# A change to a kernel

A Trainium2 kernel in raw Bass. Each change is traced through the code before it is run; then its result is given, and at the end why.

## The inputs

From the reference program:

~~~python
D_MODEL = 1024
BATCH = 1
SEQ = 256
DEPTH = 2
GRID_W = 64
Q_BLOCK = 128
HEAD_DIM = 64
ROPE_THETA = 10000.0
EPS = 1e-6
NEG_INF = -1e30
A_HEADS = 8
A_KV_HEADS = 2
B_HEADS = 8
B_BRANCHES = ((128, 1), (512, 4), (2048, 16))
NUM_BUCKETS = 32
REL_MAX_DISTANCE = 1024
C_HEADS = 16
C_Q_RANK = 256
C_KV_RANK = 128
C_NOPE_DIM = 64
C_ROPE_DIM = 32
C_V_DIM = 64
D_FF = 4 * D_MODEL
A_Q_W = A_HEADS * HEAD_DIM
A_KV_W = A_KV_HEADS * HEAD_DIM
B_W = B_HEADS * HEAD_DIM
AB_IN_W = A_Q_W + 2 * A_KV_W + 3 * B_W
AB_OUT_IN = A_Q_W + B_W
C_DOWN_W = C_Q_RANK + C_KV_RANK + C_ROPE_DIM
C_QK_DIM = C_NOPE_DIM + C_ROPE_DIM
C_OUT_IN = C_HEADS * C_V_DIM
N_EVEN = (DEPTH + 1) // 2
N_ODD = DEPTH // 2
N_MIXERS = 4
RMS_EPS = 1e-6
D_FF_2 = ((8 * D_MODEL // 3 + 255) // 256) * 256
DA_HEAD_DIM = 64
DA_HEADS = D_MODEL // (2 * DA_HEAD_DIM)
DA_QBLOCK = 128
RT_HEADS = 4
RT_KEY_DIM = D_MODEL // RT_HEADS
RT_VAL_DIM = 2 * RT_KEY_DIM
RT_CHUNK = 128
SG_WIDTH = 3 * D_MODEL
SG_GROUPS = 8
def setup_inputs(seed=0):
    out = dict(first_inputs(seed))
    for name, value in second_inputs(seed + 1).items():
        if name != "x":
            out[name + "_2"] = value
    return out
def setup_inputs(seed=0):
    import zlib
    import numpy as np
    out = dict(_drawn_inputs(seed))
    spreads = {}
    factors = {'norm_mix_g': 4.603,
     'a_q_norm_g': 8.0,
     'a_k_norm_g': 8.0,
     'c_q_norm_g': 8.0,
     'c_kv_norm_g': 4.633,
     'ffn1_norm_2': 3.913,
     'ffn2_norm_2': 5.488,
     'da_q_gain_2': 7.313,
     'da_k_gain_2': 7.709,
     'da_subln_2': 10.739,
     'rt_subln_2': 58.045}
    for name, (base, spread) in spreads.items():
        noise = np.random.default_rng([zlib.crc32(name.encode()), seed]).standard_normal(out[name].shape)
        drawn = base * np.exp(spread * noise) if base else spread * noise
        out[name] = __import__('jax').numpy.asarray(drawn.astype(out[name].dtype))
    for name, factor in factors.items():
        out[name] = (out[name] * factor).astype(out[name].dtype)
    return out
~~~

## The kernel

This version passes the check below. Parts that the changes do not touch are left out, as marked.

~~~python
from contextlib import ExitStack
import math
import numpy as np
import concourse.bass as bass
from concourse import mybir
F32 = mybir.dt.float32
F32R = mybir.dt.float32r
BF16 = mybir.dt.bfloat16
ALU = mybir.AluOpType
ACT = mybir.ActivationFunctionType
AX_X = mybir.AxisListType.X
P = 128
T = 256
TB = T // P
D = 1024
KC = D // P
SLAB = 2048
IN_W = SLAB // KC
OUT_K = SLAB // D
RAW = 6
SPLIT = 3
EPS = 1e-6
WARM = 12
FINAL_Q = 4
HD = 64
A_HEADS, B_HEADS, C_HEADS, DA_HEADS, RT_HEADS = 8, 8, 16, 8, 4
C_NOPE, C_ROPE, C_RANK = 64, 32, 256
C_QK = C_NOPE + C_ROPE
RT_DV = 512
D_FF = 4096
D_FF2 = 2816
NB = 32
BRANCHES = ((128, 1), (512, 4), (2048, 16))
LAM_INIT = 0.8 - 0.6 * math.exp(0.0)
REL = 512
WIN = 384
MLP_G = D_FF // IN_W
SWI_G = D_FF2 // IN_W
STAGES = [
# ... lines 40 to 44 left out
FIRST = {}
# ... lines 46 to 49 left out
SLABS = _n
FED = {}
# ... lines 52 to 56 left out
C_ID, C_ONES, C_BLK, C_ROTA, C_ROTC, C_FLIP = (k * P for k in range(6))
C_HOT = 6 * P
C_CNT = C_HOT + REL
C_TAB = C_CNT + REL
C_DEC = C_TAB + 4 * T + TB * T
C_ALL = C_DEC + RT_HEADS * TB * T
G_AQ, G_AK, G_CQ, G_CKV, G_DQ, G_DK, G_SUB, G_RT = 0, 1, 2, 4, 5, 6, 7, 8
G_ALL = G_RT + RT_HEADS * RT_DV // P
def after(static, i, step):
    return static if i is None else i * step + static
def program(nc, weights, x, gains, columns, consts, rel_bias, lam, scratch, out):
    with ExitStack() as ctx:
        def sb(name, shape, dt=F32):
            return ctx.enter_context(nc.sbuf_tensor(name, shape, dt))
        def sem(name):
            return ctx.enter_context(nc.semaphore(name))
        raw = sb("raw", [P, RAW, SLAB])
        whi = sb("whi", [P, SPLIT, SLAB], F32R)
        wlo = sb("wlo", [P, SPLIT, SLAB], F32R)
        h = sb("h", [P, TB, D])
        xn = sb("xn", [P, TB * D])
        xh = sb("xh", [P, KC, T], F32R)
        xl = sb("xl", [P, KC, T], F32R)
        hid = sb("hid", [P, 3, 2 * T])
# ... lines 81 to 88 left out
        eps = sb("eps", [P, 1])
        ssq = sb("ssq", [P, 3])
        table_sb = sb("table_sb", [P, 1])
        half_sum = sb("half_sum", [P, 1])
        std = sb("std", [P, TB])
        rstd = sb("rstd", [P, TB])
        mx = sb("mx", [P, 4, TB])
# ... lines 96 to 100 left out
        ident, ones, blk, rota, rotc = (mats[:, k * P:(k + 1) * P] for k in range(5))
# ... lines 102 to 105 left out
        up = [ctx.enter_context(nc.psum_tensor(f"up{k}", [P, 512], F32)) for k in range(4)]
        accs = ctx.enter_context(nc.psum_tensor("accs", [P, 4, 512], F32))
# ... lines 108 to 110 left out
        slab_used = sem("slab_used")
# ... lines 112 to 126 left out
        xh_ready = sem("xh_ready")
        xl_ready = sem("xl_ready")
        out_stored = sem("out_stored")
        SEMS = {}
        def S(name):
            if name not in SEMS:
                SEMS[name] = sem(name)
            return SEMS[name]
        def W(part, n, k, lo, hi, width=IN_W):
            return part[:, n % SPLIT, k * width + lo:k * width + hi]
        def split_high(act, m, i=None):
            act.wait_ge(raw_loaded[m % RAW], after(16 * (m // RAW + 1), i, 16))
            if m >= SPLIT:
                act.wait_ge(slab_used, after(m - SPLIT + 1, i, RAW))
            nc.scalar.copy(whi[:, m % SPLIT, :], raw[:, m % RAW, :]).then_inc(hi_ready, 1)
        def split_low(dve, m, i=None):
            dve.wait_ge(hi_ready, after(m + 1, i, RAW))
            nc.vector.tensor_tensor(wlo[:, m % SPLIT, :], raw[:, m % RAW, :],
                                    whi[:, m % SPLIT, :].bitcast(F32),
                                    ALU.subtract).then_inc(lo_ready, 1)
        def three(out_ap, sh, sl, mh, ml, first, last):
            nc.tensor.matmul(out_ap, sh, mh, start=first, stop=False)
            nc.tensor.matmul(out_ap, sh, ml, start=False, stop=False)
            return nc.tensor.matmul(out_ap, sl, mh, start=False, stop=last)
        def project_features(n, bank, blocks=(0, 1), middle=None):
            for j in blocks:
                for k in range(KC):
                    if middle and (j, k) == (0, KC // 2):
                        middle()
                    mm = three(bank[:, j * T:(j + 1) * T],
                               W(whi, n, k, j * P, (j + 1) * P), W(wlo, n, k, j * P, (j + 1) * P),
                               xh[:, k, :], xl[:, k, :], k == 0, k == KC - 1)
            return mm
        def project_tokens(n, bank, lo, hi):
            w = hi - lo
            for t in range(TB):
                for k in range(KC):
                    mm = three(bank[:, t * w:(t + 1) * w],
                               xh[:, k, t * P:(t + 1) * P], xl[:, k, t * P:(t + 1) * P],
                               W(whi, n, k, lo, hi), W(wlo, n, k, lo, hi), k == 0, k == KC - 1)
            return mm
        def project_out(n, fh, fl, first=False, last=False, blocks=range(TB), halves=range(2)):
            for t in blocks:
                for k in range(OUT_K):
                    for half in halves:
                        sl = slice(half * 512, half * 512 + 512)
                        mm = three(accs[:, 2 * t + half, :],
                                   fh(k)[:, t * P:(t + 1) * P], fl(k)[:, t * P:(t + 1) * P],
                                   W(whi, n, k, sl.start, sl.stop, D),
                                   W(wlo, n, k, sl.start, sl.stop, D),
                                   first and k == 0, last and k == OUT_K - 1)
            return mm
# ... lines 179 to 196 left out
        def stay_warm(count):
            for _ in range(count):
                nc.tensor.matmul(up[3][:, :], zero[:, 0:P], zero[:, :], start=True, stop=True)
        def first_slabs(pe, n, q):
            turn_block(pe, q, 1)
            pe.wait_ge(lo_ready, n + 1)
            pe.wait_ge(xl_ready, 4 * q + 3)
            project_features(n, up[0], middle=lambda: pe.wait_ge(xl_ready, 4 * q + 4)
                             ).then_inc(slab_used, 1)
            pe.wait_ge(lo_ready, n + 2)
            project_features(n + 1, up[1]).then_inc(slab_used, 1)
        PIECES = ((0, 0, D), (1, 0, D // 2), (1, D // 2, D))
        def tick(r, p):
            if r in (4, 5):
                return 12 + ((1, 3, 4), (2, 5, 6))[r - 4][p]
            return 3 * r + p + 1
        def tick_block(s, t):
            return 9 + 2 * t + (s - 4) if s in (4, 5) else 2 * s + t + 1
        def turn_block(pe, q, t):
            for b in (2 * t, 2 * t + 1):
                pe.wait_ge(xn_ready, 3 * q + (1 if t == 0 else b))
                for c in range(4):
                    f = t * D + (4 * (b % 2) + c) * P
                    mm = nc.tensor.transpose(up[b][:, c * P:(c + 1) * P], xn[:, f:f + P], ident)
                mm.then_inc(turned, 1)
        def square_piece(act, s, p):
            t, lo, hi = PIECES[p]
            act.wait_ge(h_ready, tick(s, p))
            nc.scalar.activation(xn[:, t * D + lo:t * D + hi], h[:, t, lo:hi], ACT.Square,
                                 accum_out=ssq[:, p:p + 1]).then_inc(sum_ready, 1)
        def root_block(act, s, t):
            act.wait_ge(sum_ready, tick(s, 2 * t))
            if t == 1:
                act.wait_ge(half_ready, s + 1)
            nc.scalar.activation(std[:, t:t + 1], ssq[:, 2 * t:2 * t + 1], ACT.Sqrt,
                                 bias=half_sum[:, :] if t else eps[:, :],
                                 scale=1.0 / D).then_inc(std_ready, 1)
        def take_high(act, q, t):
            for b in (2 * t, 2 * t + 1):
                act.wait_ge(turned, 4 * q + b + 1)
                c = 4 * (b % 2)
                nc.scalar.copy(xh[:, c:c + 4, t * P:(t + 1) * P],
                               up[b][:, :].rearrange("p (c n) -> p c n", c=4)).then_inc(xh_ready, 1)
        def norm_scalar(act, q, s, n):
            nc.scalar.activation(table_sb[:, :], eps[:, :], ACT.Sqrt)
            norms = [s - 1, s] if q == FINAL_Q else [s]
            for v in norms:
                square_piece(act, v, 0)
                root_block(act, v, 0)
            square_piece(act, norms[0], 1)
            take_high(act, q, 0)
            for v in norms:
                if v != norms[0]:
                    square_piece(act, v, 1)
# ... lines 251 to 253 left out
            split_high(act, n + 1)
        def scale_block(dve, s, t, dst, factors, done):
            dve.wait_ge(std_ready, tick_block(s, t))
            nc.vector.reciprocal(rstd[:, t:t + 1], std[:, t:t + 1]).then_inc(rstd_ready, 1)
            dve.wait_ge(rstd_ready, tick_block(s, t))
            for block_, lo, hi in PIECES:
                if block_ == t:
                    nc.vector.scalar_tensor_tensor(dst[:, lo:hi], h[:, t, lo:hi], rstd[:, t:t + 1],
                                                   factors[:, lo:hi], ALU.mult, ALU.mult).then_inc(done, 1)
        def half_bias(dve, s):
            dve.wait_ge(sum_ready, tick(s, 1))
            nc.vector.tensor_scalar(half_sum[:, :], ssq[:, 1:2], 1.0 / D, EPS, ALU.mult, ALU.add
                                    ).then_inc(half_ready, 1)
        def take_low(dve, q, t):
            for b in (2 * t, 2 * t + 1):
                dve.wait_ge(xh_ready, 4 * q + b + 1)
                c = 4 * (b % 2)
                nc.vector.tensor_tensor(xl[:, c:c + 4, t * P:(t + 1) * P],
                                        up[b][:, :].rearrange("p (c n) -> p c n", c=4),
                                        xh[:, c:c + 4, t * P:(t + 1) * P].bitcast(F32),
                                        ALU.subtract).then_inc(xl_ready, 1)
        def norm_vector(dve, q, s, n, u=None, factor=1.0):
            def scales(t):
                if q == FINAL_Q:
                    dve.wait_ge(S("final_gain"), 16)
                    scale_block(dve, s - 1, t, h[:, t, :], final_gain, h_ready)
                    if t == 1:
                        half_bias(dve, s)
                dve.wait_ge(gain_loaded, 16 * (q + 1))
                scale_block(dve, s, t, xn[:, t * D:(t + 1) * D], gain[:, :], xn_ready)
            add_piece(dve, u, 0, n, factor)
            split_low(dve, n)
            scales(0)
            add_piece(dve, u, 1, n, factor)
            take_low(dve, q, 0)
            half_bias(dve, s - (q == FINAL_Q))
            add_piece(dve, u, 2, n, factor)
            scales(1)
            take_low(dve, q, 1)
            split_low(dve, n + 1)
        def add_piece(dve, u, p, n, factor):
            if u is None:
                return
            version = u if u < 4 else u + 1
            t, lo, hi = PIECES[p]
            if p == 0:
                dve.wait_ge(h_ready, tick(version, 2))
            if p < 2:
                dve.wait_ge(acc_ready, 2 * u + p + 1)
            else:
                dve.wait_ge(slab_used, n)
            nc.vector.scalar_tensor_tensor(
                h[:, t, lo:hi], accs[:, 2 * t + lo // 512:2 * t + hi // 512, :].rearrange("p a n -> p (a n)"),
                factor, h[:, t, lo:hi], ALU.mult, ALU.add).then_inc(h_ready, 1)
        def zero_sums():
            for b in range(4):
                nc.tensor.matmul(accs[:, b, :], zero[:, 0:P], zero[:, :], start=True, stop=False)
        def feed(name, kind):
# ... lines 312 to 341 left out
            def hidden(g):
                return (lambda k: hidh[:, g % per, k, :]), (lambda k: hidl[:, g % per, k, :])
# ... lines 344 to 359 left out
        def ahead(n, name, kind, left):
            count = 2 * MLP_G if kind == "mlp" else 3 * SWI_G
            return n + 2 < SLABS and n < FIRST[name] + count - left
# ... lines 363 to 400 left out
        PROBS = 4
        def sbank(s):
            return (up[0][:, :], up[1][:, :], accs[:, 3, :])[s % 3]
# ... lines 404 to 406 left out
            def scores(u):
                for m in range(nm_s):
                    s = u * nm_s + m
                    if s >= 3:
                        if a["bias"]:
                            pe.wait_ge(S(nm + "_biased"), s - 2)
                        else:
                            pe.wait_ge(S(nm + "_exp"), TB * (s - 2))
                    for b in range(TB):
                        q, k = a["qk"](u, m)
                        mm = nc.tensor.matmul(sbank(s)[:, b * T:(b + 1) * T],
                                              q[:, b * P:(b + 1) * P], k, start=True, stop=True)
                    mm.then_inc(S(nm + "_scores"), 1)
# ... lines 420 to 447 left out
        def sub_sum(pe, a, c):
            pe.wait_ge(S(a["name"] + "_sq"), c + 1)
            if c >= 1:
                pe.wait_ge(S(a["name"] + "_sub_std"), c)
            nc.tensor.matmul(accs[:, 2, :], ones, hid[:, 2, :],
                             start=True, stop=True).then_inc(S(a["name"] + "_sub_sum"), 1)
# ... lines 454 to 468 left out
            def turned_copy(u):
                act.wait_ge(S(nm + "_turned"), u + 1)
                if u >= 2:
                    act.wait_ge(S(nm + "_o"), u - 1)
                nc.scalar.copy(hid[:, u % 2, :], up[2 + u % 2][:, :]).then_inc(S(nm + "_turned_copy"), 1)
# ... lines 474 to 527 left out
                    nc.vector.tensor_scalar(nmx[:, s % 4, :], mx[:, s % 4, :], -a["scale"], None,
                                            ALU.mult).then_inc(S(nm + "_neg_max"), 1)
# ... lines 530 to 569 left out
        def head_out(u):
            return accs[64 * (u % 2):64 * (u % 2) + 64, (u // 2) % 2, 0:T]
        def area(chunk, n):
            return big[:, chunk * T:(chunk + n) * T].rearrange("p (c n) -> p c n", n=T)
# ... lines 574 to 578 left out
        def half(u):
            return slice(64 * (u % 2), 64 * (u % 2) + 64)
        def bias_b(u, dst, src, done):
            for b in range(TB):
                ins = nc.vector.tensor_tensor(dst[:, b * T:(b + 1) * T], src[:, b * T:(b + 1) * T],
                                              toep[:, u, (1 - b) * P:(1 - b) * P + T], ALU.add)
            ins.then_inc(done, 1)
        def bias_da(u, dst, src, done):
            slope = 2.0 ** (-8.0 * (u + 1) / DA_HEADS)
            nc.vector.scalar_tensor_tensor(dst, dist, slope * 8.0, src[:, :], ALU.mult,
                                           ALU.add).then_inc(done, 1)
# ... lines 590 to 609 left out
        sq2, rs2, qn2, t2 = (xn[:, k * 512:(k + 1) * 512] for k in range(4))
        n_ab = FIRST["ab_in"]
        AB_PLAIN = [1, 3, 5, 6, 7, 8]
        def width(j):
            return 2 * T if j < 2 else T
        def ab_tensor(pe):
            first_slabs(pe, n_ab, 0)
            for s in range(1, 9):
                n = n_ab + s
                pe.wait_ge(lo_ready, n + 1)
                if s >= 4:
                    if s % 2 == 0:
                        pe.wait_ge(S("ab_normed"), (s - 4) // 2 + 1)
                    else:
                        pe.wait_ge(S("ab_plain"), AB_PLAIN.index(s - 4) + 1)
                    if s == 8:
                        pe.wait_ge(S("ab_v"), 1)
                bank = up[s % 4]
                if s == 4:
                    project_features(n, bank, (0,))
                    for t in range(TB):
                        for k in range(KC):
                            mm = three(bank[:, T + t * P:T + (t + 1) * P],
                                       xh[:, k, t * P:(t + 1) * P], xl[:, k, t * P:(t + 1) * P],
                                       W(whi, n, k, P, 2 * P), W(wlo, n, k, P, 2 * P),
                                       k == 0, k == KC - 1)
                elif s >= 7:
                    mm = project_tokens(n, bank, 0, IN_W)
                elif s >= 2:
                    mm = project_features(n, bank)
                if s >= 2:
                    mm.then_inc(slab_used, 1)
                j, w = (s - 1) // 2, width((s - 1) // 2)
                if s in (1, 3, 5):
                    pe.wait_ge(S("ab_sq"), j + 1)
                    nc.tensor.matmul(accs[:, 0, 0:w], blk, sq2[:, 0:w], start=True,
                                     stop=True).then_inc(S("ab_sum"), 1)
                if s in (2, 4, 6):
                    pe.wait_ge(S("ab_normed"), j + 1)
                    nc.tensor.matmul(accs[:, 1, 0:w], rota, qn2[:, 0:w], start=True,
                                     stop=True).then_inc(S("ab_rot"), 1)
        def ab_scalar(act):
            for s in range(9):
                n = n_ab + s
                split_high(act, n + 2)
                if s in (0, 2, 4):
                    w = width(s // 2)
                    act.wait_ge(slab_used, n + 1)
                    nc.scalar.activation(sq2[:, 0:w], up[s % 4][:, 0:w], ACT.Square).then_inc(S("ab_sq"), 1)
                if s in (1, 3, 5):
                    j, w = s // 2, width(s // 2)
                    act.wait_ge(S("ab_sum"), j + 1)
                    if j:
                        act.wait_ge(S("ab_normed"), j)
                    nc.scalar.activation(rs2[:, 0:w], accs[:, 0, 0:w], ACT.Sqrt,
                                         bias=eps[:, :], scale=1.0 / HD).then_inc(S("ab_std"), 1)
        def ab_vector(dve):
            for s in range(9):
                n = n_ab + s
                split_low(dve, n + 2)
                if s in (1, 3, 5):
                    j, w = s // 2, width(s // 2)
                    dve.wait_ge(S("ab_std"), j + 1)
                    nc.vector.reciprocal(rs2[:, 0:w], rs2[:, 0:w]).then_inc(S("ab_rstd"), 1)
                    dve.wait_ge(S("ab_rstd"), j + 1)
                    g = cols[:, G_AQ:G_AQ + 1] if j < 2 else cols[:, G_AK:G_AK + 1]
                    nc.vector.scalar_tensor_tensor(qn2[:, 0:w], up[(s - 1) % 4][:, 0:w], g, rs2[:, 0:w],
                                                   ALU.mult, ALU.mult).then_inc(S("ab_normed"), 1)
                    if j == 2:
                        nc.vector.tensor_copy(va[:, :, :].rearrange("p t n -> p (t n)"), up[0][:, T:2 * T]
                                              ).then_inc(S("ab_v"), 1)
                if s in (2, 4, 6):
                    j, w = s // 2 - 1, width(s // 2 - 1)
                    dve.wait_ge(S("ab_normed"), j + 1)
                    dst = (qa[:, 2 * j:2 * j + 2, :] if j < 2 else ka[:, :, :])
                    for c in range(w // T):
                        nc.vector.tensor_tensor(dst[:, c, :], qn2[:, c * T:(c + 1) * T], cosA,
                                                ALU.mult).then_inc(S("ab_cos"), 1)
                    dve.wait_ge(S("ab_rot"), j + 1)
                    for c in range(w // T):
                        nc.vector.tensor_tensor(t2[:, c * T:(c + 1) * T], accs[:, 1, c * T:(c + 1) * T],
                                                sinA, ALU.mult).then_inc(S("ab_sin"), 1)
                    dve.wait_ge(S("ab_cos"), min(2 * j + 2, 5))
                    dve.wait_ge(S("ab_sin"), min(2 * j + 2, 5))
                    flat = dst.rearrange("p c n -> p (c n)")
                    nc.vector.tensor_tensor(flat, flat, t2[:, 0:w], ALU.add).then_inc(S("ab_roped"), 1)
                if s in AB_PLAIN:
                    dve.wait_ge(slab_used, n + 1)
                    if s < 7:
                        at = 2 * (s == 3 or s == 6)
                        dst = (qb if s < 5 else kb_)[:, at:at + 2, :]
                    else:
                        dst = vb[:, :, (s - 7) * IN_W:(s - 6) * IN_W]
                    nc.vector.tensor_copy(dst, up[s % 4][:, :].rearrange("p (c n) -> p c n", c=2)
                                          ).then_inc(S("ab_plain"), 1)
        def table_tensor(pe):
            pe.wait_ge(S("rel_loaded"), 48)
            nc.tensor.matmul(up[0][0:B_HEADS, :], rel_sb[:, :], hot_sb[:, :], start=True,
                             stop=True).then_inc(S("rel_table"), 1)
# ... lines 709 to 716 left out
        def table_vector(dve):
            dve.wait_ge(S("rel_table"), 1)
            nc.vector.scalar_tensor_tensor(tab_sb[:, :], up[0][0:B_HEADS, :], 8.0, cnt_sb[:, :],
                                           ALU.mult, ALU.add).then_inc(S("rel_sum"), 1)
        def toeplitz_vector(dve):
            for r in range(2):
                for c in range(4):
                    dve.wait_ge(S("rel_flipped"), 4 * r + c + 1)
                    nc.vector.tensor_copy(toep[:, 4 * r + c, :], up[c][:, 0:WIN]).then_inc(S("rel_taken"), 1)
        rel_sb = sb("rel_sb", [NB, B_HEADS])
        hot_sb = sub_rstd[0:NB, :]
        cnt_sb = sub_o[0:B_HEADS, :]
        tab_sb = big[0:B_HEADS, 30 * T:30 * T + REL]
# ... lines 730 to 874 left out
        BANKS6 = [up[k][:, :] for k in range(4)] + [accs[:, k, :] for k in (2, 3)]
        DA_JOB = {0: 0, 1: 1, 3: 2, 4: 3}
        def da_tensor(pe):
            def turn_of_six(i):
                for j in range(6):
                    n = n_d + j
                    if i is not None or j >= 2:
                        pe.wait_ge(lo_ready, after(n + 1, i, RAW))
                        pe.wait_ge(S("da_free"), after(j + 1, i, 6))
                        (project_tokens(n, BANKS6[j], 0, IN_W) if j % 3 == 2
                         else project_features(n, BANKS6[j])).then_inc(slab_used, 1)
                    if j - 1 in DA_JOB:
                        b = DA_JOB[j - 1]
                        pe.wait_ge(S("da_sq"), after(b + 1, i, 4))
                        nc.tensor.matmul(accs[:, b % 2, :], blk, xn[:, (b % 2) * 512:(b % 2 + 1) * 512],
                                         start=True, stop=True).then_inc(S("da_sum"), 1)
            first_slabs(pe, n_d, 5)
            turn_of_six(None)
            with pe.Fori(1, 2) as i:
                turn_of_six(i)
        def da_scalar(act):
            with act.Fori(0, 2) as i:
                for j in range(6):
                    n = n_d + j
                    split_high(act, n + 2, i)
                    if j in DA_JOB:
                        b = DA_JOB[j]
                        act.wait_ge(slab_used, after(n + 1, i, RAW))
                        nc.scalar.activation(xn[:, (b % 2) * 512:(b % 2 + 1) * 512], BANKS6[j], ACT.Square
                                             ).then_inc(S("da_sq"), 1)
                    if j - 1 in DA_JOB:
                        b = DA_JOB[j - 1]
                        act.wait_ge(S("da_sum"), after(b + 1, i, 4))
                        act.wait_ge(S("da_free"), after((5, 6, 7, 8)[b], i, 6))
                        nc.scalar.activation(xn[:, 1024 + (b % 2) * 512:1536 + (b % 2) * 512],
                                             accs[:, b % 2, :], ACT.Sqrt, bias=eps[:, :],
                                             scale=1.0 / HD).then_inc(S("da_std"), 1)
        def da_vector(dve):
            dve.sem_inc(S("da_free"), 6)
            with dve.Fori(0, 2) as i:
                for j in range(6):
                    n = n_d + j
                    split_low(dve, n + 2, i)
                    if j - 1 in DA_JOB:
                        b = DA_JOB[j - 1]
                        rs = xn[:, 1024 + (b % 2) * 512:1536 + (b % 2) * 512]
                        dve.wait_ge(S("da_std"), after(b + 1, i, 4))
                        nc.vector.reciprocal(rs, rs).then_inc(S("da_rstd"), 1)
                        dve.wait_ge(S("da_rstd"), after(b + 1, i, 4))
                        dst = big[:, bass.ds(i * (4 * T) + (2 * (b // 2) + 8 * (b % 2)) * T, 2 * T)]
                        g = cols[:, G_DQ + b % 2:G_DQ + b % 2 + 1]
                        nc.vector.scalar_tensor_tensor(dst, BANKS6[j - 1], g, rs, ALU.mult, ALU.mult
                                                       ).then_inc(S("da_free"), 1)
                    if j % 3 == 2:
                        dve.wait_ge(slab_used, after(n + 1, i, RAW))
                        for t in range(TB):
                            ins = nc.vector.tensor_copy(
                                big[:, bass.ds(i * (2 * T) + (16 * T + t * 4 * T + (j // 3) * T), T)],
                                BANKS6[j][:, t * T:(t + 1) * T])
                        ins.then_inc(S("da_free"), 1)
        def lambda_scalar(act):
            act.wait_ge(S("lam_sums"), 2)
            nc.scalar.activation(ls[:, 2:4], ls[:, 0:2], ACT.Exp).then_inc(S("lam_exp"), 1)
# ... lines 938 to 992 left out
        n_ro = FIRST["rt_out"]
        sqr = [sub_rstd, sub_o]
        def ret_tensor(pe):
            def scores(u):
                for kb in range(TB):
                    for c in range(2):
                        mm = nc.tensor.matmul(up[u % 2][:, kb * T:(kb + 1) * T],
                                              kr[:, 2 * u + c, kb * P:(kb + 1) * P], qr[:, 2 * u + c, :],
                                              start=c == 0, stop=c == 1)
                mm.then_inc(S("r_scores"), 1)
            def out_(u):
                pe.wait_ge(S("r_low"), u + 1)
                if u == RT_HEADS - 1:
                    last_slabs(pe, n_ro + 2 * u, *(features(4 * (u % 2) + 2 * s) for s in range(2)), 9)
                    return
                for s in range(2):
                    n = n_ro + 2 * u + s
                    pe.wait_ge(lo_ready, n + 1)
                    project_out(n, *features(4 * (u % 2) + 2 * s), first=(u == 0 and s == 0)
                                ).then_inc(slab_used, 1)
            pe.wait_ge(S("rt_free"), 4 + 4 * RT_HEADS)
            pe.wait_ge(S("rt_gated"), 2 + 2 * RT_HEADS)
            scores(0)
            for u in range(RT_HEADS):
# ... lines 1017 to 1024 left out
                                              start=kb == 0, stop=kb == TB - 1)
                mm.then_inc(S("r_values"), 1)
                if u + 1 < RT_HEADS:
                    if u >= 1:
                        pe.wait_ge(S("r_std"), u)
                    scores(u + 1)
                if u >= 1:
                    out_(u - 1)
                pe.wait_ge(S("r_sq"), u + 1)
                for c in range(4):
                    mm = nc.tensor.matmul(up[u % 2][:, 0:T], ones, sqr[c // 2][:, (c % 2) * T:(c % 2 + 1) * T],
                                          start=c == 0, stop=c == 3)
                mm.then_inc(S("r_sum"), 1)
            out_(RT_HEADS - 1)
        def ret_scalar(act):
            for u in range(RT_HEADS):
                act.wait_ge(S("r_values"), u + 1)
                if u >= 1:
                    act.wait_ge(S("r_low"), u)
                for c in range(2):
                    ins = nc.scalar.activation(sqr[c][:, :], up[2 + c][:, :], ACT.Square)
                ins.then_inc(S("r_sq"), 1)
                act.wait_ge(S("r_sum"), u + 1)
                nc.scalar.activation(hid[:, 2, 0:T], up[u % 2][:, 0:T], ACT.Sqrt, bias=eps[:, :],
                                     scale=1.0 / RT_DV).then_inc(S("r_std"), 1)
                act.wait_ge(S("r_gate"), u + 1)
                if u >= 2:
                    act.wait_ge(slab_used, n_ro + 2 * (u - 1))
                for c in range(2):
                    ins = nc.scalar.copy(xh[:, 4 * (u % 2) + 2 * c:4 * (u % 2) + 2 * c + 2, :],
                                         sqr[c][:, :].rearrange("p (c n) -> p c n", c=2))
                ins.then_inc(S("r_high"), 1)
                split_high(act, n_ro + 2 * u + 2)
                if u + 1 < RT_HEADS:
                    split_high(act, n_ro + 2 * u + 3)
        def ret_vector(dve):
            def decayed(u):
                dve.wait_ge(S("r_scores"), u + 1)
                if u >= 2:
                    dve.wait_ge(S("r_values"), u - 1)
                nc.vector.tensor_tensor(hid[:, u % 2, :], up[u % 2][:, :], decay[:, u, :], ALU.mult
                                        ).then_inc(S("r_decayed"), 1)
            dve.wait_ge(S("decay_loaded"), 16)
            decayed(0)
            for u in range(RT_HEADS):
                if u + 1 < RT_HEADS:
                    decayed(u + 1)
                dve.wait_ge(S("r_std"), u + 1)
                nc.vector.reciprocal(hid[:, 2, T:2 * T], hid[:, 2, 0:T]).then_inc(S("r_rstd"), 1)
                dve.wait_ge(S("r_rstd"), u + 1)
                for c in range(4):
                    nc.vector.scalar_tensor_tensor(
                        sqr[c // 2][:, (c % 2) * T:(c % 2 + 1) * T], up[2 + c // 2][:, (c % 2) * T:(c % 2 + 1) * T],
                        cols[:, G_RT + 4 * u + c:G_RT + 4 * u + c + 1], hid[:, 2, T:2 * T], ALU.mult,
                        ALU.mult).then_inc(S("r_normed"), 1)
                dve.wait_ge(S("r_normed"), 4 * (u + 1))
                for c in range(2):
                    ins = nc.vector.tensor_tensor(
                        sqr[c][:, :], sqr[c][:, :],
                        gr[:, 4 * u + 2 * c:4 * u + 2 * c + 2, :].rearrange("p c n -> p (c n)"), ALU.mult)
                ins.then_inc(S("r_gate"), 1)
                dve.wait_ge(S("r_high"), u + 1)
                for c in range(2):
                    xs = slice(4 * (u % 2) + 2 * c, 4 * (u % 2) + 2 * c + 2)
                    ins = nc.vector.tensor_tensor(xl[:, xs, :].rearrange("p c n -> p (c n)"), sqr[c][:, :],
                                                  xh[:, xs, :].rearrange("p c n -> p (c n)").bitcast(F32),
                                                  ALU.subtract)
                ins.then_inc(S("r_low"), 1)
                if u + 1 < RT_HEADS:
                    split_low(dve, n_ro + 2 * u + 2)
                    split_low(dve, n_ro + 2 * u + 3)
        def features(c):
            return (lambda k: xh[:, c + k, :]), (lambda k: xl[:, c + k, :])
        def out_tensor(pe, name, done, count, q):
            for d, c in zip(done, count):
                pe.wait_ge(S(d), c)
            for s in range(2):
                n = FIRST[name] + s
                pe.wait_ge(lo_ready, n + 1)
                project_out(n, *features(2 * s), first=s == 0).then_inc(slab_used, 1)
            last_slabs(pe, FIRST[name] + 2, features(4), features(6), q)
        def out_scalar(act, name):
            for s in range(3):
                split_high(act, FIRST[name] + s + 2)
        def out_vector(dve, name):
            for s in range(2):
                split_low(dve, FIRST[name] + s + 2)
# ... lines 1112 to 1301 left out
    def angles(pos, dim):
        inv = f32(10000.0) ** (-np.arange(0, dim, 2, dtype=f32) / f32(dim))
        return pos.astype(f32)[:, None] * inv[None, :]
# ... lines 1305 to 1319 left out
def in_slabs(w):
    n = w.shape[1] // IN_W
    return w.reshape(KC, P, n, IN_W).transpose(2, 1, 0, 3).reshape(n, P, SLAB)
def out_slabs(w):
    n = w.shape[0] // (OUT_K * P)
    return w.reshape(n, OUT_K, P, D).transpose(0, 2, 1, 3).reshape(n, P, SLAB)
# ... lines 1326 to 1344 left out
    def mlp(k):
        return feed_order([in_slabs(i["mlp_w1"][k])], out_slabs(i["mlp_w2"][k]))
    def swi(win, wout):
        return feed_order([in_slabs(win[:, :D_FF2]), in_slabs(win[:, D_FF2:])], out_slabs(wout))
# ... lines 1349 to 1375 left out
    def twice(v):
        return np.concatenate([v, v])
# ... lines 1378 to 1383 left out
def kernel(**inputs):
# ... lines 1385 to 1390 left out
    args = [nc.dram_tensor(k, v.shape, F32, kind="ExternalInput").ap() for k, v in arrays.items()]
    scratch = nc.dram_tensor("rel_scratch", (B_HEADS, REL), F32, kind="Internal").ap()
    out = nc.dram_tensor("out", (1, T, D), F32, kind="ExternalOutput").ap()
# ... lines 1394 to 1396 left out
~~~

## The check

Each version is built for the chip and then run in the instruction-level simulator with its race detector on. The run must end, and the outputs must be finite and agree with the reference within bounds. A version can fail by a data race, a semaphore race, a deadlock, NaN or inf, wrong values, a read of memory that it has not written, or a refusal by the build. The simulator fills memory that was never written with NaN and refuses most reads of bytes that still belong to an earlier tile. The race detector takes semaphore waits and drains, with what follows from them, as order. Queue order serves between TensorE's matmuls and transposes, except in the row-tile case below; on another engine it does not order a compute instruction's write after an earlier compute instruction's read, whatever the distance. It also counts as data races, when nothing orders them, two engines on one PSUM bank and 32-partition quadrant, reads included; two matmuls from different row tiles of one tiling mode into one bank and quadrant; and two Pool instructions in which different Q7 cores both read or both write the same 16 partitions, the cores being counted from each operand's start partition. A wait on an engine's compute instruction covers its earlier compute instructions. Most reads of SBUF or PSUM bytes last written under another tensor's name are refused, padding included.

## Change 1, to the kernel above

~~~diff
--- before.py
+++ after.py
@@ -89,6 +89,8 @@
         eps = sb("eps", [P, 1])
         ssq = sb("ssq", [P, 3])
         table_sb = sb("table_sb", [P, 1])
+        std8 = sb("std8", [P, 2, 8])
+        rstd8 = sb("rstd8", [P, 2, 8])
         half_sum = sb("half_sum", [P, 1])
         std = sb("std", [P, TB])
         rstd = sb("rstd", [P, TB])
@@ -148,18 +150,16 @@
             nc.tensor.matmul(out_ap, sh, mh, start=first, stop=False)
             nc.tensor.matmul(out_ap, sh, ml, start=False, stop=False)
             return nc.tensor.matmul(out_ap, sl, mh, start=False, stop=last)
-        def project_features(n, bank, blocks=(0, 1), middle=None):
+        def project_features(n, bank, blocks=(0, 1)):
             for j in blocks:
                 for k in range(KC):
-                    if middle and (j, k) == (0, KC // 2):
-                        middle()
                     mm = three(bank[:, j * T:(j + 1) * T],
                                W(whi, n, k, j * P, (j + 1) * P), W(wlo, n, k, j * P, (j + 1) * P),
                                xh[:, k, :], xl[:, k, :], k == 0, k == KC - 1)
             return mm
-        def project_tokens(n, bank, lo, hi):
+        def project_tokens(n, bank, lo=0, hi=IN_W, blocks=range(TB)):
             w = hi - lo
-            for t in range(TB):
+            for t in blocks:
                 for k in range(KC):
                     mm = three(bank[:, t * w:(t + 1) * w],
                                xh[:, k, t * P:(t + 1) * P], xl[:, k, t * P:(t + 1) * P],
@@ -200,9 +200,17 @@
         def first_slabs(pe, n, q):
             turn_block(pe, q, 1)
             pe.wait_ge(lo_ready, n + 1)
-            pe.wait_ge(xl_ready, 4 * q + 3)
-            project_features(n, up[0], middle=lambda: pe.wait_ge(xl_ready, 4 * q + 4)
-                             ).then_inc(slab_used, 1)
+            for half in range(2):
+                pe.wait_ge(xh_ready, 4 * q + 3 + half)
+                for k in range(4 * half, 4 * half + 4):
+                    nc.tensor.matmul(up[0][:, 0:T], W(whi, n, k, 0, P), xh[:, k, :], start=k == 0, stop=False)
+                    nc.tensor.matmul(up[0][:, 0:T], W(wlo, n, k, 0, P), xh[:, k, :], start=False, stop=False)
+            for half in range(2):
+                pe.wait_ge(xl_ready, 4 * q + 3 + half)
+                for k in range(4 * half, 4 * half + 4):
+                    nc.tensor.matmul(up[0][:, 0:T], W(whi, n, k, 0, P), xl[:, k, :], start=False,
+                                     stop=k == KC - 1)
+            project_features(n, up[0], (1,)).then_inc(slab_used, 1)
             pe.wait_ge(lo_ready, n + 2)
             project_features(n + 1, up[1]).then_inc(slab_used, 1)
         PIECES = ((0, 0, D), (1, 0, D // 2), (1, D // 2, D))
@@ -243,8 +251,8 @@
             for v in norms:
                 square_piece(act, v, 0)
                 root_block(act, v, 0)
+            take_high(act, q, 0)
             square_piece(act, norms[0], 1)
-            take_high(act, q, 0)
             for v in norms:
                 if v != norms[0]:
                     square_piece(act, v, 1)
@@ -281,13 +289,13 @@
                         half_bias(dve, s)
                 dve.wait_ge(gain_loaded, 16 * (q + 1))
                 scale_block(dve, s, t, xn[:, t * D:(t + 1) * D], gain[:, :], xn_ready)
+            split_low(dve, n)
             add_piece(dve, u, 0, n, factor)
-            split_low(dve, n)
             scales(0)
             add_piece(dve, u, 1, n, factor)
             take_low(dve, q, 0)
+            add_piece(dve, u, 2, n, factor)
             half_bias(dve, s - (q == FINAL_Q))
-            add_piece(dve, u, 2, n, factor)
             scales(1)
             take_low(dve, q, 1)
             split_low(dve, n + 1)
@@ -305,6 +313,15 @@
             nc.vector.scalar_tensor_tensor(
                 h[:, t, lo:hi], accs[:, 2 * t + lo // 512:2 * t + hi // 512, :].rearrange("p a n -> p (a n)"),
                 factor, h[:, t, lo:hi], ALU.mult, ALU.add).then_inc(h_ready, 1)
+        def sum_tokens(dst, squares, heads, first=True, last=True):
+            return nc.tensor.matmul(dst, squares, heads, start=first, stop=last)
+        def spread(dst, column):
+            heads = column.shape[1]
+            w = P // heads
+            for m in range(heads):
+                mm = nc.tensor.matmul(dst[m * w:(m + 1) * w, :], column[:, m:m + 1].broadcast_to([P, w]),
+                                      ident, start=True, stop=True)
+            return mm
         def zero_sums():
             for b in range(4):
                 nc.tensor.matmul(accs[:, b, :], zero[:, 0:P], zero[:, :], start=True, stop=False)
@@ -613,6 +630,13 @@
         def width(j):
             return 2 * T if j < 2 else T
         def ab_tensor(pe):
+            def head_sums(j, w):
+                pe.wait_ge(S("ab_sq"), j + 1)
+                if j:
+                    pe.wait_ge(S("ab_normed"), j)
+                for m in range(w // P):
+                    mm = sum_tokens(accs[:, 0, 2 * m:2 * m + 2], sq2[:, m * P:(m + 1) * P], heads2)
+                mm.then_inc(S("ab_sum"), 1)
             first_slabs(pe, n_ab, 0)
             for s in range(1, 9):
                 n = n_ab + s
@@ -625,7 +649,12 @@
                     if s == 8:
                         pe.wait_ge(S("ab_v"), 1)
                 bank = up[s % 4]
-                if s == 4:
+                j, w = (s - 1) // 2, width((s - 1) // 2)
+                if s in (1, 3, 5) and s > 1:
+                    project_features(n, bank, (0,))
+                    head_sums(j, w)
+                    mm = project_features(n, bank, (1,))
+                elif s == 4:
                     project_features(n, bank, (0,))
                     for t in range(TB):
                         for k in range(KC):
@@ -639,11 +668,13 @@
                     mm = project_features(n, bank)
                 if s >= 2:
                     mm.then_inc(slab_used, 1)
-                j, w = (s - 1) // 2, width((s - 1) // 2)
+                if s == 1:
+                    head_sums(j, w)
                 if s in (1, 3, 5):
-                    pe.wait_ge(S("ab_sq"), j + 1)
-                    nc.tensor.matmul(accs[:, 0, 0:w], blk, sq2[:, 0:w], start=True,
-                                     stop=True).then_inc(S("ab_sum"), 1)
+                    pe.wait_ge(S("ab_rstd"), j + 1)
+                    for m in range(w // P):
+                        mm = spread(accs[:, 0, m * P:(m + 1) * P], rstd8[:, 0, 2 * m:2 * m + 2])
+                    mm.then_inc(S("ab_spread"), 1)
                 if s in (2, 4, 6):
                     pe.wait_ge(S("ab_normed"), j + 1)
                     nc.tensor.matmul(accs[:, 1, 0:w], rota, qn2[:, 0:w], start=True,
@@ -659,9 +690,7 @@
                 if s in (1, 3, 5):
                     j, w = s // 2, width(s // 2)
                     act.wait_ge(S("ab_sum"), j + 1)
-                    if j:
-                        act.wait_ge(S("ab_normed"), j)
-                    nc.scalar.activation(rs2[:, 0:w], accs[:, 0, 0:w], ACT.Sqrt,
+                    nc.scalar.activation(std8[:, 0, 0:w // HD], accs[:, 0, 0:w // HD], ACT.Sqrt,
                                          bias=eps[:, :], scale=1.0 / HD).then_inc(S("ab_std"), 1)
         def ab_vector(dve):
             for s in range(9):
@@ -670,8 +699,10 @@
                 if s in (1, 3, 5):
                     j, w = s // 2, width(s // 2)
                     dve.wait_ge(S("ab_std"), j + 1)
-                    nc.vector.reciprocal(rs2[:, 0:w], rs2[:, 0:w]).then_inc(S("ab_rstd"), 1)
-                    dve.wait_ge(S("ab_rstd"), j + 1)
+                    nc.vector.reciprocal(rstd8[:, 0, 0:w // HD], std8[:, 0, 0:w // HD]).then_inc(S("ab_rstd"), 1)
+                    dve.wait_ge(S("ab_spread"), j + 1)
+                    nc.vector.tensor_copy(rs2[:, 0:w], accs[:, 0, 0:w]).then_inc(S("ab_root"), 1)
+                    dve.wait_ge(S("ab_root"), j + 1)
                     g = cols[:, G_AQ:G_AQ + 1] if j < 2 else cols[:, G_AK:G_AK + 1]
                     nc.vector.scalar_tensor_tensor(qn2[:, 0:w], up[(s - 1) % 4][:, 0:w], g, rs2[:, 0:w],
                                                    ALU.mult, ALU.mult).then_inc(S("ab_normed"), 1)
@@ -723,6 +754,7 @@
                 for c in range(4):
                     dve.wait_ge(S("rel_flipped"), 4 * r + c + 1)
                     nc.vector.tensor_copy(toep[:, 4 * r + c, :], up[c][:, 0:WIN]).then_inc(S("rel_taken"), 1)
+        heads2 = blk[:, 0:P:HD]
         rel_sb = sb("rel_sb", [NB, B_HEADS])
         hot_sb = sub_rstd[0:NB, :]
         cnt_sb = sub_o[0:B_HEADS, :]
@@ -878,16 +910,27 @@
             def turn_of_six(i):
                 for j in range(6):
                     n = n_d + j
-                    if i is not None or j >= 2:
+                    project = project_tokens if j % 3 == 2 else project_features
+                    apart = i is not None or j >= 2
+                    if apart:
                         pe.wait_ge(lo_ready, after(n + 1, i, RAW))
                         pe.wait_ge(S("da_free"), after(j + 1, i, 6))
-                        (project_tokens(n, BANKS6[j], 0, IN_W) if j % 3 == 2
-                         else project_features(n, BANKS6[j])).then_inc(slab_used, 1)
+                        project(n, BANKS6[j], blocks=(0,))
                     if j - 1 in DA_JOB:
                         b = DA_JOB[j - 1]
                         pe.wait_ge(S("da_sq"), after(b + 1, i, 4))
-                        nc.tensor.matmul(accs[:, b % 2, :], blk, xn[:, (b % 2) * 512:(b % 2 + 1) * 512],
-                                         start=True, stop=True).then_inc(S("da_sum"), 1)
+                        pe.wait_ge(S("da_free"), after(j + 3, i, 6))
+                        for m in range(4):
+                            mm = sum_tokens(accs[:, b % 2, 2 * m:2 * m + 2],
+                                            xn[:, (b % 2) * 512 + m * P:(b % 2) * 512 + (m + 1) * P], heads2)
+                        mm.then_inc(S("da_sum"), 1)
+                    if apart:
+                        project(n, BANKS6[j], blocks=(1,)).then_inc(slab_used, 1)
+                    if j - 1 in DA_JOB:
+                        pe.wait_ge(S("da_rstd"), after(b + 1, i, 4))
+                        for m in range(4):
+                            mm = spread(accs[:, b % 2, m * P:(m + 1) * P], rstd8[:, b % 2, 2 * m:2 * m + 2])
+                        mm.then_inc(S("da_spread"), 1)
             first_slabs(pe, n_d, 5)
             turn_of_six(None)
             with pe.Fori(1, 2) as i:
@@ -897,18 +940,16 @@
                 for j in range(6):
                     n = n_d + j
                     split_high(act, n + 2, i)
+                    if j - 1 in DA_JOB:
+                        b = DA_JOB[j - 1]
+                        act.wait_ge(S("da_sum"), after(b + 1, i, 4))
+                        nc.scalar.activation(std8[:, b % 2, :], accs[:, b % 2, 0:8], ACT.Sqrt,
+                                             bias=eps[:, :], scale=1.0 / HD).then_inc(S("da_std"), 1)
                     if j in DA_JOB:
                         b = DA_JOB[j]
                         act.wait_ge(slab_used, after(n + 1, i, RAW))
                         nc.scalar.activation(xn[:, (b % 2) * 512:(b % 2 + 1) * 512], BANKS6[j], ACT.Square
                                              ).then_inc(S("da_sq"), 1)
-                    if j - 1 in DA_JOB:
-                        b = DA_JOB[j - 1]
-                        act.wait_ge(S("da_sum"), after(b + 1, i, 4))
-                        act.wait_ge(S("da_free"), after((5, 6, 7, 8)[b], i, 6))
-                        nc.scalar.activation(xn[:, 1024 + (b % 2) * 512:1536 + (b % 2) * 512],
-                                             accs[:, b % 2, :], ACT.Sqrt, bias=eps[:, :],
-                                             scale=1.0 / HD).then_inc(S("da_std"), 1)
         def da_vector(dve):
             dve.sem_inc(S("da_free"), 6)
             with dve.Fori(0, 2) as i:
@@ -919,8 +960,10 @@
                         b = DA_JOB[j - 1]
                         rs = xn[:, 1024 + (b % 2) * 512:1536 + (b % 2) * 512]
                         dve.wait_ge(S("da_std"), after(b + 1, i, 4))
-                        nc.vector.reciprocal(rs, rs).then_inc(S("da_rstd"), 1)
-                        dve.wait_ge(S("da_rstd"), after(b + 1, i, 4))
+                        nc.vector.reciprocal(rstd8[:, b % 2, :], std8[:, b % 2, :]).then_inc(S("da_rstd"), 1)
+                        dve.wait_ge(S("da_spread"), after(b + 1, i, 4))
+                        nc.vector.tensor_copy(rs, accs[:, b % 2, :]).then_inc(S("da_root"), 1)
+                        dve.wait_ge(S("da_root"), after(b + 1, i, 4))
                         dst = big[:, bass.ds(i * (4 * T) + (2 * (b // 2) + 8 * (b % 2)) * T, 2 * T)]
                         g = cols[:, G_DQ + b % 2:G_DQ + b % 2 + 1]
                         nc.vector.scalar_tensor_tensor(dst, BANKS6[j - 1], g, rs, ALU.mult, ALU.mult
@@ -1000,6 +1043,11 @@
                                               kr[:, 2 * u + c, kb * P:(kb + 1) * P], qr[:, 2 * u + c, :],
                                               start=c == 0, stop=c == 1)
                 mm.then_inc(S("r_scores"), 1)
+            def spread_root(u):
+                pe.wait_ge(S("r_rstd"), u + 1)
+                for t in range(TB):
+                    mm = spread(up[u % 2][:, T + t * P:T + (t + 1) * P], rstd8[:, u % 2, t:t + 1])
+                mm.then_inc(S("r_spread"), 1)
             def out_(u):
                 pe.wait_ge(S("r_low"), u + 1)
                 if u == RT_HEADS - 1:
@@ -1008,8 +1056,11 @@
                 for s in range(2):
                     n = n_ro + 2 * u + s
                     pe.wait_ge(lo_ready, n + 1)
-                    project_out(n, *features(4 * (u % 2) + 2 * s), first=(u == 0 and s == 0)
-                                ).then_inc(slab_used, 1)
+                    f = features(4 * (u % 2) + 2 * s)
+                    project_out(n, *f, first=(u == 0 and s == 0), blocks=(0,))
+                    if s == 0:
+                        spread_root(u + 1)
+                    project_out(n, *f, first=(u == 0 and s == 0), blocks=(1,)).then_inc(slab_used, 1)
             pe.wait_ge(S("rt_free"), 4 + 4 * RT_HEADS)
             pe.wait_ge(S("rt_gated"), 2 + 2 * RT_HEADS)
             scores(0)
@@ -1025,16 +1076,18 @@
                                               start=kb == 0, stop=kb == TB - 1)
                 mm.then_inc(S("r_values"), 1)
                 if u + 1 < RT_HEADS:
-                    if u >= 1:
-                        pe.wait_ge(S("r_std"), u)
                     scores(u + 1)
+                pe.wait_ge(S("r_sq"), u + 1)
+                for t in range(TB):
+                    for c in range(4):
+                        mm = sum_tokens(up[u % 2][:, t:t + 1],
+                                        sqr[c // 2][:, (c % 2) * T + t * P:(c % 2) * T + (t + 1) * P],
+                                        ones[:, 0:1], c == 0, c == 3)
+                mm.then_inc(S("r_sum"), 1)
                 if u >= 1:
                     out_(u - 1)
-                pe.wait_ge(S("r_sq"), u + 1)
-                for c in range(4):
-                    mm = nc.tensor.matmul(up[u % 2][:, 0:T], ones, sqr[c // 2][:, (c % 2) * T:(c % 2 + 1) * T],
-                                          start=c == 0, stop=c == 3)
-                mm.then_inc(S("r_sum"), 1)
+                else:
+                    spread_root(0)
             out_(RT_HEADS - 1)
         def ret_scalar(act):
             for u in range(RT_HEADS):
@@ -1045,8 +1098,10 @@
                     ins = nc.scalar.activation(sqr[c][:, :], up[2 + c][:, :], ACT.Square)
                 ins.then_inc(S("r_sq"), 1)
                 act.wait_ge(S("r_sum"), u + 1)
-                nc.scalar.activation(hid[:, 2, 0:T], up[u % 2][:, 0:T], ACT.Sqrt, bias=eps[:, :],
+                nc.scalar.activation(std8[:, u % 2, 0:TB], up[u % 2][:, 0:TB], ACT.Sqrt, bias=eps[:, :],
                                      scale=1.0 / RT_DV).then_inc(S("r_std"), 1)
+                if u >= 1:
+                    split_high(act, n_ro + 2 * u + 1)
                 act.wait_ge(S("r_gate"), u + 1)
                 if u >= 2:
                     act.wait_ge(slab_used, n_ro + 2 * (u - 1))
@@ -1055,8 +1110,6 @@
                                          sqr[c][:, :].rearrange("p (c n) -> p c n", c=2))
                 ins.then_inc(S("r_high"), 1)
                 split_high(act, n_ro + 2 * u + 2)
-                if u + 1 < RT_HEADS:
-                    split_high(act, n_ro + 2 * u + 3)
         def ret_vector(dve):
             def decayed(u):
                 dve.wait_ge(S("r_scores"), u + 1)
@@ -1070,13 +1123,17 @@
                 if u + 1 < RT_HEADS:
                     decayed(u + 1)
                 dve.wait_ge(S("r_std"), u + 1)
-                nc.vector.reciprocal(hid[:, 2, T:2 * T], hid[:, 2, 0:T]).then_inc(S("r_rstd"), 1)
-                dve.wait_ge(S("r_rstd"), u + 1)
+                nc.vector.reciprocal(rstd8[:, u % 2, 0:TB], std8[:, u % 2, 0:TB]).then_inc(S("r_rstd"), 1)
+                dve.wait_ge(S("r_spread"), u + 1)
+                nc.vector.tensor_copy(hid[:, 2, T:2 * T], up[u % 2][:, T:2 * T]).then_inc(S("r_root"), 1)
+                dve.wait_ge(S("r_root"), u + 1)
                 for c in range(4):
                     nc.vector.scalar_tensor_tensor(
                         sqr[c // 2][:, (c % 2) * T:(c % 2 + 1) * T], up[2 + c // 2][:, (c % 2) * T:(c % 2 + 1) * T],
                         cols[:, G_RT + 4 * u + c:G_RT + 4 * u + c + 1], hid[:, 2, T:2 * T], ALU.mult,
                         ALU.mult).then_inc(S("r_normed"), 1)
+                if u >= 1:
+                    split_low(dve, n_ro + 2 * u + 1)
                 dve.wait_ge(S("r_normed"), 4 * (u + 1))
                 for c in range(2):
                     ins = nc.vector.tensor_tensor(
@@ -1092,7 +1149,6 @@
                 ins.then_inc(S("r_low"), 1)
                 if u + 1 < RT_HEADS:
                     split_low(dve, n_ro + 2 * u + 2)
-                    split_low(dve, n_ro + 2 * u + 3)
         def features(c):
             return (lambda k: xh[:, c + k, :]), (lambda k: xl[:, c + k, :])
         def out_tensor(pe, name, done, count, q):
~~~

### Trace

1. Hunks, in order.
- `std8`, `rstd8`: two new `[P, 2, 8]` F32 buffers, 64 bytes per partition each.
- `project_features` loses `middle`; `project_tokens` gains `blocks` and defaults.
- `first_slabs`: block 0 of slab n into `up[0][:, 0:T]`, `xh` terms first, then `xl`.
- `norm_scalar`: `take_high(act, q, 0)` before `square_piece(norms[0], 1)`.
- `norm_vector`: `split_low(n)` before piece 0; piece 2 before `half_bias`.
- New `sum_tokens`, `spread`.
- ab: sums per token in `accs[:, 0]`, root in `std8`, spread back, copied to `rs2`; semaphores `ab_spread`, `ab_root`.
- `heads2 = blk[:, 0:P:HD]`.
- da: the same in `accs[:, b % 2]`, with `da_spread`, `da_root`; the `da_free` wait moves from ACT to PE.
- ret: the same in `up[u % 2]`, with `r_spread`, `r_root`; `r_std` wait removed; slab splits moved.

2. Does `first_slabs` overwrite `up[0]` while `take_low` b=0 still reads it? The old code waited `xl_ready` 4q+3; now the first matmul follows only `xh_ready` 4q+3. But `turn_block(pe, q, 1)` waits `xn_ready` 3q+2, incremented by `scales(1)`, which the DVE issues after `take_low(dve, q, 0)`. A wait on a compute instruction covers earlier compute instructions of that engine, so both readers are finished. `xh` chunks 0..3 need b=0 and b=2: 4q+3 covers them; chunks 4..7 need 4q+4, waited in half 1. The `xl` halves are waited alike. `start` comes once at k=0, and block 1's `start` clears the bank's bits only after block 0 is complete, which the Trainium skill's PSUM page allows, since data stays. Closed.

3. Can moved `take_high` overwrite live `xh`? It writes columns 0:P after `turned` 4q+1, a PE increment covering the matmuls before it. `last_slabs` is left out. `project_out` for t=1 reads only `t * P:(t + 1) * P`, bytes 128..255, disjoint from 0:P. Does it block? `turned` needs `xn_ready` 3q+1 from `scales(0)`, which needs std block 0, issued before `take_high`. No cycle in the printed lines.

4. `norm_vector`: `split_low(n)` waits `hi_ready` n+1; `split_high(n)` waits `slab_used` n-2. In `out_scalar`, slab n is split at s=2, before the norm. The wait asks for neither the last two slabs nor an added piece. Piece 2 waits `slab_used` n and then `half_bias` waits `sum_ready` for piece 1, whose `h_ready` was given before. In the final norm the `h_ready` order is 13, 14, 15, 16, 17, 18 as `tick` wants: `half_bias` increments no `h_ready`. `ssq[:, 1]` is overwritten for the second norm only after tick 17, given after `half_bias(s-1)`. Closed.

5. Shapes of the new helpers. `sum_tokens`: lhsT `[128 features, 128 tokens]`, rhs `heads2` `[P, 2]` at columns 0 and 64, output `[128, 2]`. With w=512, m=0..3 fills columns 0..7, and `w // HD` = 8. With w=256, it fills 4 and reads 4. `spread`: lhsT is one column broadcast to 64, rhs `ident`, output rows m*64..+64 each equal to the column over tokens: head m's value. Output partitions 0 and 64 are column tiles; K=128 in both, so there is one row tile. Step 0 on a stationary operand is an ordinary element step along the free dimension. All operands are F32 in SBUF, and outputs are F32 in PSUM. `blk` is written with the other constants, under the same name.

6. ab buffers. j=0: PE sums after `ab_sq` 1; ACT reads `accs[:, 0, 0:8]`, increments `ab_std`; DVE takes the reciprocal, `ab_rstd` 1; PE spreads into the bank ACT has left; DVE waits `ab_spread` 1 and copies. j=1: `head_sums` waits `ab_normed` 1, issued after the copy, so the bank is free. `std8` rewritten by ACT after `ab_sum` 2, which carries `ab_normed` 1 and hence the old reciprocal. `rstd8` rewritten after DVE's own wait on `ab_spread` 1. `rs2` rewritten after `ab_spread` 2, which carries `ab_normed` 1, the last read of `rs2`. `rs2` is read after `ab_root`. Closed by those waits.

7. ab progress. PE s=3: block 0, then `ab_sq` 2 needs `slab_used` n_ab+3, given at s=2. ACT s=3 splits n_ab+5 needing `slab_used` n_ab+3, then the root. DVE s=3 spreads, then plain waits `slab_used` n_ab+4, which PE gives before waiting `ab_rstd` 2. s=5: `slab_used` n_ab+5 given at s=4, `ab_normed` 2 from s=3. s=1: `slab_used` n_ab+1 suffices for the split of n_ab+3. No cycle.

8. da counts. `da_free` starts at 6; trip 0 gives 7 (b0), 8 (b1), 9, 10 (b2), 11 (b3), 12. PE waits j+3: j=1 wants 4, j=2 wants 5, j=4 wants 7, j=5 wants 8: b2 follows b0's read of `accs[:, 0]`, b3 follows b1's. Trip 1: j=1 wants 10, j=2 wants 11, j=4 wants 13, j=5 wants 14, again the previous user. These waits cover `std8` and the `rs` slice too; `rstd8` is covered by DVE's `da_spread` wait. `da_rstd`, `da_spread`, `da_root` rise four per trip, matching `after(b + 1, i, 4)`.

9. da progress. PE j=4: block 0, `da_sq` 3 needs `slab_used` n_d+4 (given at j=3), `da_free` 7 old. ACT j=4 splits n_d+6 needing n_d+4, then takes the root before its own square, which needs n_d+5, given by PE after block 1. Had the square stayed first, it would still be met; either way no cycle. Squares b2 overwrite `xn[:, 0:512]` after ACT waited `da_sum` 1. Closed.

10. ret, removed `r_std` wait. `scores(u+1)` writes `up[(u+1) % 2]`, last read by DVE's root copy of head u-1. `values(u)` precedes it on PE; its waits are in the left-out part. It rewrites `up[2]`, `up[3]`, which DVE reads in `r_normed` for u-1, issued after that root copy. Any wait guarding that overwrite also covers the copy and, through `r_rstd`, ACT's root read. This place rests on unseen lines. `sum_tokens` into `up[u % 2]` needs `decayed(u)` finished, which `values(u)` must have for its operand.

11. ret progress and slots. u=1: sum(1) waits ACT square, which waits `r_low` 1. `out_(0)` does block 0, then `spread_root(1)` needs the ACT root, placed before `split_high(n_ro+3)`. That split wants `slab_used` n_ro+1, given after block 1. u=2: split +5 wants n_ro+3, from `out_(1)` s=0; u=3: split +7 wants n_ro+5, split +8 wants n_ro+6, both from `out_(2)`. DVE splits +2; +3, +4; +5, +6; +7: no slab lost and order kept. Slab +3 is used in `out_(1)`, after its split in u=1. `spread_root` runs for 0, then 1, 2, 3 through `out_(0..2)`. The squares are overwritten after `r_spread`, behind PE's sums; `hid[:, 2, T:2T]` is rewritten after DVE's earlier `r_normed` wait. `std8` at u=2 follows `r_low` 2.

12. Accumulation: ret sums for t=0 finish before t=1's `start`; splitting `project_out` by block keeps `start` once per `accs` bank, and the interposed spread is in `up`.

13. No fault follows. The riskiest access is `scores(u+1)` over `up[(u+1) % 2]`, ordered by the `values(u)` guard on `up[2]` and `up[3]`; next is `first_slabs` on `up[0]`, closed by `xn_ready`. The forecast is that the check is met.

Verdict before the run: it passes the check (chance of passing: 88 in 100).

### Result

The version passed the check.

## Why change 1 passed

A near version deadlocked:

~~~text
DeadlockException: Deadlock detected!
simulate(): machine quiescent with 39 timeline(s) still parked — deadlock:
  core 0 I-10895: parked on SemWait { wait: SyncWait { sync_type: semaphore, id: 96, ant_name: Some("barrier_Pool_Activation_PE_DVE_SP_gather"), wait_mode: sem_ge_imm, wait_value: Some(4), wait_reg: None }, receive_overhead_ns: 8 }
  core 0 I-10898: parked on SemWait { wait: SyncWait { sync_type: semaphore, id: 107, ant_name: Some("lo_ready"), wait_mode: sem_ge_reg, wait_value: None, wait_reg: Some("SP_tmp_66") }, receive_overhead_ns: 0 }
[cut]
~~~

From that version to this one:

~~~diff
--- before.py
+++ after.py
@@ -1101,4 +1101,6 @@
                 nc.scalar.activation(std8[:, u % 2, 0:TB], up[u % 2][:, 0:TB], ACT.Sqrt, bias=eps[:, :],
                                      scale=1.0 / RT_DV).then_inc(S("r_std"), 1)
+                if u >= 1:
+                    split_high(act, n_ro + 2 * u + 1)
                 act.wait_ge(S("r_gate"), u + 1)
                 if u >= 2:
@@ -1109,6 +1111,4 @@
                 ins.then_inc(S("r_high"), 1)
                 split_high(act, n_ro + 2 * u + 2)
-                if u + 1 < RT_HEADS:
-                    split_high(act, n_ro + 2 * u + 3)
         def ret_vector(dve):
             def decayed(u):
@@ -1133,4 +1133,6 @@
                         cols[:, G_RT + 4 * u + c:G_RT + 4 * u + c + 1], hid[:, 2, T:2 * T], ALU.mult,
                         ALU.mult).then_inc(S("r_normed"), 1)
+                if u >= 1:
+                    split_low(dve, n_ro + 2 * u + 1)
                 dve.wait_ge(S("r_normed"), 4 * (u + 1))
                 for c in range(2):
@@ -1148,5 +1150,4 @@
                 if u + 1 < RT_HEADS:
                     split_low(dve, n_ro + 2 * u + 2)
-                    split_low(dve, n_ro + 2 * u + 3)
         def features(c):
             return (lambda k: xh[:, c + k, :]), (lambda k: xl[:, c + k, :])
~~~

The riskiest place is the retention output loop. `out_(u)` now calls `spread_root(u + 1)` between the two blocks of its first slab, and the sums of head u+1 precede `out_(u)` on TensorE.

`split_high(m)` waits `slab_used` m-2. In the near version, ACT at u=0 ended with the split of n_ro+3, which needs `slab_used` n_ro+1, given only by block 1 of slab n_ro in `out_(0)`. Before that, TensorE waits `r_sq` 2 and then `r_rstd` 2. ACT gives `r_sq` 2 and `r_std` 2 in its next trip, behind the parked split. DVE likewise parks on `hi_ready` n_ro+4. That is a cycle.

Here `if u >= 1:` with `split_high(act, n_ro + 2 * u + 1)` stands after the `r_std` increment, so the root of head 1 is out before ACT waits for n_ro+1. `split_low` of the same slab stands before `r_gate`. Later trips hold too: +5 wants n_ro+3, and +7 wants n_ro+5.

The message shows a `lo_ready` wait with a register from SP and a barrier. These are likely downstream of the cycle; the lines shown name no ret semaphore, and the rest of the message is cut. The rule comes from the code: engine streams run in order, and a wait must not stand before the increment it depends on.

On a chip. No chip run of this version is shown, and a pass in the simulator leaves that open.

The trace in hindsight. The forecast was right. Step 11 decided it: the root stands before `split_high(n_ro+3)`, whose `slab_used` n_ro+1 comes after block 1. That is the very order the near version lacked, though step 13 ranked another access as riskiest.

Step 7 is false in "DVE s=3 spreads": TensorE issues `spread`, and DVE waits `ab_spread` 2 and copies. Its counts hold. Step 3 is false in "bytes 128..255": the slice counts F32R columns of four bytes, so these are columns 128..255. They are still disjoint from `0:P`.

Step 10 rested on left-out waits before the values matmuls. The pass settles that doubt for the checker only. Step 3 also left `last_slabs` open, and the pass settles it likewise.

To carry over. When a matmul that waits on another engine's result is placed ahead of or inside a projection that frees a weight slab, check that the other engine produces that result before any split that waits for that slab to be freed.
